# A change to a kernel

A Trainium2 kernel in Tile for eight cores. Each change is traced through the code before it is run; then its result is given, and at the end why.

## The inputs

From the reference program:

~~~python
D_MODEL = 1024
BATCH = 1
SEQ = 128
DEPTH = 4
DEC_BATCH = 1
DEC_SEQ = 512
PAST_LEN = 128
GRID_W = 64
N_MIXERS = 4
N_ATTN = (DEPTH + 3) // 4
N_SGU = (DEPTH + 2) // 4
N_SCONV = (DEPTH + 1) // 4
N_FOURIER = DEPTH // 4
N_HEADS = 16
N_KV_HEADS = 4
HEAD_DIM = 64
Q_PER_KV = N_HEADS // N_KV_HEADS
WINDOW = 128
BLOCK = 128
ROPE_THETA = 10000.0
SGU_CHUNK = 128
SGU_GROUPS = 8
SGU_GROUP_DIM = D_MODEL // SGU_GROUPS
FOURIER_GROUPS = 8
FOURIER_GROUP_DIM = D_MODEL // FOURIER_GROUPS
CONV_W = 3
D_FF = 2816
EPS = 1e-6
NEG_BIG = -1e30
kernel_name = 'hybrid_diffusion_prefix_step'
_drawn_inputs = setup_float32
def setup_float32(seed: int = 0) -> dict:
    key = jax.random.key(0)
    ks = jax.random.split(key, 32)
    D = D_MODEL
    qkv_out = (N_HEADS + 2 * N_KV_HEADS) * HEAD_DIM
    def nrm(k, shape, scale):
        return jax.random.normal(k, shape, jnp.float32) * scale
    return {
        'x_prompt': nrm(ks[0], (BATCH, SEQ, D), 1.0),
        'x_sample': nrm(ks[1], (DEC_BATCH, DEC_SEQ, D), 1.0),
        'cache_k': nrm(ks[2], (DEC_BATCH, N_ATTN, PAST_LEN, N_KV_HEADS, HEAD_DIM), 1.0),
        'cache_v': nrm(ks[3], (DEC_BATCH, N_ATTN, PAST_LEN, N_KV_HEADS, HEAD_DIM), 1.0),
        'c': nrm(ks[4], (DEC_BATCH, D), 1.0),
        'c_ctx': nrm(ks[5], (D,), 1.0),
        'ada_w': nrm(ks[6], (DEPTH, D, 6 * D), 0.5 * D ** -0.5),
        'ada_b': nrm(ks[7], (DEPTH, 6 * D), 0.02),
        'norm_mix_g': 1.0 + nrm(ks[8], (DEPTH, D), 0.02),
        'norm_ffn_g': 1.0 + nrm(ks[9], (DEPTH, D), 0.02),
        'final_g': 1.0 + nrm(ks[10], (D,), 0.02),
        'attn_wqkv': nrm(ks[11], (N_ATTN, D, qkv_out), D ** -0.5),
        'attn_wo': nrm(ks[12], (N_ATTN, N_HEADS * HEAD_DIM, D), (N_HEADS * HEAD_DIM) ** -0.5),
        'attn_sink': nrm(ks[13], (N_ATTN, N_HEADS), 0.5),
        'sgu_w_in': nrm(ks[14], (N_SGU, D, 2 * D), D ** -0.5),
        'sgu_ln_g': 1.0 + nrm(ks[15], (N_SGU, D), 0.02),
        'sgu_w_s': nrm(ks[16], (N_SGU, SGU_GROUPS, SGU_CHUNK, SGU_CHUNK), SGU_CHUNK ** -0.5),
        'sgu_b_s': 1.0 + nrm(ks[17], (N_SGU, SGU_GROUPS, SGU_CHUNK), 0.02),
        'sgu_w_out': nrm(ks[18], (N_SGU, D, D), D ** -0.5),
        'sc_w_in': nrm(ks[19], (N_SCONV, D, 3 * D), D ** -0.5),
        'sc_conv': nrm(ks[20], (N_SCONV, CONV_W, D), CONV_W ** -0.5),
        'sc_w_out': nrm(ks[21], (N_SCONV, D, D), D ** -0.5),
        'fn_w_out': nrm(ks[22], (N_FOURIER, D, D), D ** -0.5),
        'ffn_w_up': nrm(ks[23], (DEPTH, D, 2 * D_FF), D ** -0.5),
        'ffn_conv': nrm(ks[24], (DEPTH, CONV_W, 2 * D_FF), CONV_W ** -0.5),
        'ffn_w_down': nrm(ks[25], (DEPTH, D_FF, D), D_FF ** -0.5),
    }
def setup_float32(seed=0):
    import zlib
    import numpy as np
    out = dict(_drawn_inputs(seed))
    spreads = {}
    factors = {'cache_k': 3.572,
     'cache_v': 2.884,
     'norm_mix_g': 2.983,
     'norm_ffn_g': 4.581,
     'final_g': 8.268,
     'attn_sink': 64.0,
     'sgu_ln_g': 23.505,
     'sgu_b_s': 23.622}
    for name, (base, spread) in spreads.items():
        noise = np.random.default_rng([zlib.crc32(name.encode()), seed]).standard_normal(out[name].shape)
        drawn = base * np.exp(spread * noise) if base else spread * noise
        out[name] = __import__('jax').numpy.asarray(drawn.astype(out[name].dtype))
    for name, factor in factors.items():
        out[name] = (out[name] * factor).astype(out[name].dtype)
    return out
def setup_inputs():
    return {k: jnp.asarray(v).astype(jnp.bfloat16) for k, v in setup_float32(0).items()}
~~~

## The kernel

This version passes the check below. Parts that the changes do not touch are left out, as marked.

~~~python
import numpy as np
import ml_dtypes
import concourse.bass as bass
from concourse import mybir
AL = mybir.AluOpType
AF = mybir.ActivationFunctionType
BF = mybir.dt.bfloat16
F32 = mybir.dt.float32
AX = mybir.AxisListType
MESH = ("core_a", "core_b", "hbm")
GROUPS = [list(range(8))]
W = 644
EPS = 1e-6
def input_shard_spec():
    return {
        "x_prompt": (None, None, MESH),
        "x_sample": (None, None, MESH),
        "cache_k": (None, None, None, ("core_a", "core_b"), None),
        "cache_v": (None, None, None, ("core_a", "core_b"), None),
        "norm_mix_g": (None, MESH),
        "norm_ffn_g": (None, MESH),
        "final_g": (MESH,),
# ... lines 23 to 68 left out
def _col(j):
    return 1 if j == 0 else 131 + 128 * (j - 1)
def _cols(c, cut):
    return ((0, 130), (130, cut), (cut, W))[c]
def _toks(c, cut):
    return ((1, 129), (131, cut), (cut, 643))[c]
def _starts(lo, hi):
    n = -(-(hi - lo) // 128)
    return [lo + 128 * q for q in range(n - 1)] + [hi - 128]
PAD = (129, 130, 643)
TILES = ((0,), (1, 2), (3, 4))
class _Tile:
    def __init__(self, name, shape, dt, cls=None):
        self.name, self.shape, self.dt, self.cls = name, list(shape), dt, cls
        self.real, self.acc, self.uses, self.slot = None, [], 0, None
        self.ids = np.arange(int(np.prod(shape[1:]))).reshape(shape[1:])
        self.esz = 2 if dt == BF else 4
    def __getitem__(self, i):
        return _View(self, (0, self.shape[0]), self.ids, ())[i]
class _View:
    def __init__(self, tile, pr, ids, chain):
        self.tile, self.pr, self.ids, self.chain = tile, pr, ids, chain
    @property
    def shape(self):
        return [self.pr[1] - self.pr[0], *self.ids.shape]
    def __getitem__(self, i):
        if not isinstance(i, tuple):
            i = (i,)
        a, b, _ = i[0].indices(self.pr[1] - self.pr[0])
        return _View(self.tile, (self.pr[0] + a, self.pr[0] + b), self.ids[i[1:]], (*self.chain, ("i", i)))
    def rearrange(self, pat, **kw):
        ids = self.ids.reshape(-1)
        names = pat.split("->")[1].split()[1:]
        if all(n in kw for n in names):
            ids = self.ids.reshape([kw[n] for n in names])
        return _View(self.tile, self.pr, ids, (*self.chain, ("r", pat, kw)))
    def to_broadcast(self, shape):
        return _View(self.tile, self.pr, np.broadcast_to(self.ids, shape[1:]), (*self.chain, ("b", shape)))
# ... lines 107 to 124 left out
def _real(v):
    return v.real() if isinstance(v, _View) else v
class _Op:
    __slots__ = ("eng", "cost", "calls", "deps", "temps", "succ", "prio", "start", "end", "dma", "table", "n", "ins",
                 "paced", "left", "chunk", "cols", "alts", "stage")
class _Engine:
    def __init__(self, rec, eng, real):
        self._rec, self._eng, self._real = rec, eng, real
    def __getattr__(self, name):
        rec, eng, real = self._rec, self._eng, self._real
        def call(*args, **kw):
            outs = [args[0]] if args and "out" not in kw else [kw["out"]]
            if "accum_out" in kw:
                outs.append(kw["accum_out"])
            views = [v for v in (*args, *kw.values()) if isinstance(v, _View)]
            reads = [v for v in views if not any(v is o for o in outs)]
            if name == "matmul" and not kw["start"]:
                reads.append(outs[0])
            rec.add(eng, _cost(eng, name, outs, reads, kw), getattr(real, name), args, kw, outs, reads,
                    table=_TABLE.get(str(kw.get("func")).split(".")[-1]) if eng == "ACT" else None)
        return call
_TABLE = {"Silu": 1, "Gelu_apprx_tanh": 2, "Exp": 3}
def _n(v):
    return v.ids.size
def _cost(eng, name, outs, reads, kw):
    n = max([_n(outs[0])] + [_n(r) for r in reads])
    if eng == "PE":
        return max(25.0, _n(outs[0]) / 1.9)
    if eng == "DVE":
        vs = [v for v in (*outs, *reads) if _n(v) > 2]
        fast = all(v.tile.esz == 2 and v.tile.cls not in ("PS", "PU") for v in vs)
        if name == "scalar_tensor_tensor" or "reduce" in name:
            return 122 + n / 0.96
        if name == "tensor_tensor":
            return 65 + n / (1.92 if fast else 0.96)
        ptr = any(isinstance(kw.get(k), _View) for k in ("scalar1", "scalar2"))
        return (130 if ptr else 65) + n / (3.84 if fast else 0.96)
    if eng == "ACT":
        return 95 + n / 1.4 + 93 * sum(isinstance(kw.get(k), _View) for k in ("bias", "scale")) + (90 if "accum_out" in kw else 0)
    if kw.get("op") == AL.pow:
        return 500 + 80 * n
    return 110 + n * (2.0 if name == "tensor_tensor" else 1.0)
class _Rec:
    LAT = 125.0
    def __init__(self, nc, pool):
        self.nc, self.ops, self.group, self.pool_ = nc, [], None, pool
        self.chunk, self.stage, self.stages = 0, 0, 0
        self.pe = _Engine(self, "PE", nc.tensor)
        self.dve = _Engine(self, "DVE", nc.vector)
        self.act = _Engine(self, "ACT", nc.scalar)
        self.pool = _Engine(self, "POOL", nc.gpsimd)
    def tile(self, name, shape, dt):
        t = _Tile(name, shape, dt)
        t.real = self.pool_.tile(list(shape), dt, name=name)
        return t
    def of_chunk(self, pos):
        def wrap(f):
            def g(*a, **kw):
                was = self.chunk, self.stage
                self.stages += 1
                self.chunk, self.stage = a[pos], self.stages
                f(*a, **kw)
                self.chunk, self.stage = was
            return g
        return wrap
    def temp(self, cls, shape, dt):
        return _Tile(cls, shape, dt, cls)
    def add(self, eng, cost, fn, args, kw, outs, reads, table=None, dma=None, paced=False):
        if self.group is not None and eng == "PE":
            op = self.group
            if op.eng is None:
                op.eng, op.n = "PE", len(self.ops)
                self.ops.append(op)
            op.cost += cost
        else:
            op = self._new(eng, cost)
            op.n = len(self.ops)
            self.ops.append(op)
        op.dma, op.table, op.paced = dma, table, paced
        if eng == "PE":
            op.cols += max(60.0, _n(outs[0])) * (4 if outs[0].tile.cls and reads[0].tile.esz == 4 else 1)
        op.calls.append((fn, args, kw))
        for v, w in [(r, False) for r in reads] + [(o, True) for o in outs]:
            t = v.tile
            mask = np.zeros(t.ids.size, bool)
            mask[v.ids.reshape(-1)] = True
            p0, p1 = v.pr
            keep = []
            for a in t.acc:
                o2, w2, q0, q1, m2 = a
                if (w or w2) and o2 is not op and p0 < q1 and q0 < p1 and (mask & m2).any():
                    op.deps.add(o2)
                    if w and p0 <= q0 and p1 >= q1 and not (m2 & ~mask).any():
                        continue
                if o2 is op and w2 == w and (p0, p1) == (q0, q1):
                    mask |= m2
                    continue
                keep.append(a)
            keep.append((op, w, p0, p1, mask))
            t.acc = keep
            if t.cls and t not in op.temps:
                op.temps.append(t)
                t.uses += 1
        return op
    def either(self, *ways):
        ops, self.ops = self.ops, []
        alts, first = {}, None
        for eng, name, args, kw in ways:
            side = {"DVE": self.dve, "ACT": self.act, "POOL": self.pool}[eng]
            outs = [args[0]] if args and "out" not in kw else [kw["out"]]
            reads = [v for v in (*args, *kw.values()) if isinstance(v, _View) and v is not outs[0]]
            alts[eng] = (_cost(eng, name, outs, reads, kw), [(getattr(side._real, name), args, kw)])
            first = first or (eng, name, args, kw, outs, reads)
        self.ops = ops
        eng, name, args, kw, outs, reads = first
        op = self.add(eng, alts[eng][0], alts[eng][1][0][0], args, kw, outs, reads)
        op.alts = alts
        return op
    def _new(self, eng, cost):
        op = _Op()
        op.eng, op.cost, op.calls, op.deps, op.temps, op.succ = eng, cost, [], set(), [], []
        op.chunk, op.cols, op.alts, op.stage = self.chunk, 0.0, None, self.stage
        op.chunk, op.cols, op.alts, op.stage = self.chunk, 0.0, None, self.stage
        op.dma, op.table, op.ins, op.paced = None, None, None, False
        return op
    def __enter__(self):
        self.group = self._new(None, 0.0)
    def __exit__(self, *a):
        self.group = None
    def draw(self, slots, seed=None, jitter=0.0, lead=(0.0, 0.0, 0.0), recorded=0.0, slack=100.0, backlog=1.0, offs=None):
        ops = self.ops
        rng = np.random.default_rng(seed) if jitter else None
        for o in ops:
            o.succ, o.left = [], len(o.deps)
            o.start = None
        for o in ops:
            for d in o.deps:
                d.succ.append(o)
        for o in reversed(ops):
            span = o.cost + (o.dma[0] + o.dma[1] if o.dma else 0) + self.LAT
            if rng is not None:
                span *= 1 + jitter * rng.standard_normal()
            o.prio = span + max([s.prio for s in o.succ], default=0.0)
        for o in ops:
            o.prio += lead[o.chunk] - recorded * o.n + (offs[o.stage] if offs else 0.0)
        free = {c: [[0.0, i] for i in range(k)] for c, k in slots.items()}
        held, left = {}, {}
        clock = dict.fromkeys(("PE", "DVE", "ACT", "POOL", "SP"), 0.0)
        table, dma = None, 0.0
        TICK, HOT, COLD = 3413.0, 0.513, 0.834
        count = {}
        def pe_run(t, cols, n):
            while cols > 0:
                k = int(t // TICK)
                ns = HOT if count.get(k - 1, 0.0) >= 3100 else COLD
                room = max(1.0, ((k + 1) * TICK - t) / ns)
                c = min(cols, room)
                count[k] = count.get(k, 0.0) + c
                t += c * ns
                cols -= c
            return t
        ready = {e: [] for e in clock}
        for o in ops:
            if not o.left:
                for e in (o.alts or (o.eng,)):
                    ready[e].append((0.0, o))
        order = []
        while len(order) < len(ops):
            best = None
            for e, cand in ready.items():
                if not cand:
                    continue
                t0 = clock[e]
                ests = []
                for i, (r, o) in enumerate(cand):
                    s = max(r, t0)
                    if o.alts:
                        fin = {e2: max(r, clock[e2]) + w[0] + backlog * sum(q.cost for r2, q in ready[e2] if q is not o and r2 <= s and q.prio > o.prio and (not q.alts or q.eng == e2))
                               for e2, w in o.alts.items()}
                        if min(fin.values()) + slack < fin[e]:
                            continue
                    if o.paced:
                        s = max(s, dma - o.dma[0])
                    ok = True
                    for t in o.temps:
                        if id(t) not in held:
                            f = free[t.cls]
                            if not f:
                                ok = False
                                break
                            s = max(s, min(f)[0])
                    if ok:
                        ests.append((s, i, o))
                if not ests:
                    continue
                lo = min(ests, key=lambda q: q[0])[0]
                win = 40.0 if e != "SP" else 0.0
                s, i, o = max((q for q in ests if q[0] <= lo + win), key=lambda q: q[2].prio - (1283 if q[2].table and q[2].table != table else 0))
                if best is None or s < best[0]:
                    best = (s, i, o, e)
            if best is None:
                raise RuntimeError("no place for any temporary: " + str({c: len(f) for c, f in free.items()}))
            s, i, o, e = best
            if o.alts:
                for e2 in o.alts:
                    ready[e2] = [q for q in ready[e2] if q[1] is not o]
                o.eng = e
                o.cost, o.calls = o.alts[e]
            else:
                ready[e].pop(i)
            cost = o.cost
            if o.eng == "PE":
                cost = pe_run(s, o.cols, len(o.calls)) - s
            if o.table and o.table != table:
                cost += 1283
                table = o.table
            o.start, o.end = s, s + cost
            clock[o.eng] = o.end
            done = o.end
            if o.dma:
                lead, dur, tail = o.dma[0], o.dma[1], o.dma[2]
                begin = max(dma, s + lead)
                dma = begin + dur
                done = o.end = begin + dur + tail
            for t in o.temps:
                if id(t) not in held:
                    f = free[t.cls]
                    b = min(f)
                    f.remove(b)
                    held[id(t)], left[id(t)] = b[1], t.uses
                    t.slot = b[1]
                left[id(t)] -= 1
                if not left[id(t)]:
                    free[t.cls].append([done + self.LAT, t.slot])
            for q in o.succ:
                q.left -= 1
                if not q.left:
                    r = max(d.end for d in q.deps) + self.LAT
                    for e2 in (q.alts or (q.eng,)):
                        ready[e2].append((r, q))
            order.append(o)
        self.total = max(o.end for o in ops)
        return order
    def snapshot(self, order):
        return [(o, o.start, o.end, [t.slot for t in o.temps]) for o in order]
    def emit(self, snap, places, tc, dep):
        import bisect
        for o, s, e, sl in snap:
            for t, k in zip(o.temps, sl):
                t.slot = k
                t.real = places[t.cls][k]
            o.start, o.end = s, e
        done = sorted(((o.end, o.n, o) for o, *_ in snap if o.eng != "SP"), key=lambda q: q[:2])
        ends = [q[0] for q in done]
        last = None
        for o, *_ in sorted(snap, key=lambda q: q[1]):
            for fn, args, kw in o.calls:
                o.ins = fn(*[_real(a) for a in args], **{k: _real(v) for k, v in kw.items()})
            if o.paced and o.start > 3000:
                k = bisect.bisect_right(ends, o.start) - 1
                while k >= 0 and (done[k][2].ins is None or done[k][2].eng == "POOL"):
                    k -= 1
                if k >= 0 and done[k][2] is not last:
                    tc.add_manual_dep(o.ins.ins, done[k][2].ins.ins.name, dep, reason="prefetch pace")
def kernel(tc, ins, outs):
    nc = tc.nc
    P = 128
    ins = {k: v[tuple(slice(None) for _ in v.shape)] for k, v in ins.items()}
    outs = [v[tuple(slice(None) for _ in v.shape)] for v in outs]
    small_np, big_np, mine_np = _consts()
    mine_d = nc.inline_tensor(mine_np, name="c_mine")
    small_d = nc.inline_tensor(small_np, name="c_small")
    big_d = nc.inline_tensor(big_np, name="c_big")
    R = _Rec(nc, None)
    T, V, A, G = R.pe, R.dve, R.act, R.pool
    from contextlib import ExitStack
    with ExitStack() as ctx:
        wp = ctx.enter_context(tc.sbuf_pool(name="wp", bufs=1))
        pm = ctx.enter_context(tc.psum_pool(name="pm", bufs=1))
        R.pool_ = wp
        DEP = mybir.DependencyInfo(mybir.DependencyClass.Sync, mybir.DependencyReason.DATA)
        pid = nc.sync.partition_id()
        c128 = pid * 128
        def wt(shape, name, dt=BF):
            return R.tile(name, shape, dt)
        def load(dst, src, eng="SP", rate=None, lead=1300):
            run = dst.shape[-1] * dst.tile.esz
            if rate is None:
                rate = 332.0 if run >= 512 else 0.7 * run
            nbytes = (dst.shape[0] * _n(dst)) * dst.tile.esz
            R.add(eng, 60, nc.sync.dma_start if eng == "SP" else nc.scalar.dma_start, (), dict(out=dst, in_=src),
                  [dst], [], dma=(lead, max(60.0, nbytes / rate), 1500), paced=True)
        xrow = wt([P, 5, P], "xrow")
        load(xrow[:, 0], ins["x_prompt"][0])
# ... lines 419 to 445 left out
        def store(dst, src):
            R.add("SP", 60, nc.sync.dma_start, (), dict(out=dst, in_=src), [], [src], dma=(1300, src.shape[0] * _n(src) * 2 / (332.0 if src.shape[-1] >= 256 or len(src.shape) == 2 else 90.0), 500))
        def wdyn(dst, src, off, n):
            for k in (0, 4):
                load(dst[:, k:k + 4], src.rearrange("(k p) f -> p k f", p=P)[:, k:k + 4, bass.ds(off, n)])
        def wsq(dst, src):
            for k in (0, 4):
                load(dst[:, k:k + 4], src.rearrange("(k p) f -> p k f", p=P)[:, k:k + 4])
# ... lines 454 to 456 left out
        def load_ada(l, ii):
            for i in ii:
                wdyn(ada[l][:, :, i, :], ins["ada_w"][l], c128 + 1024 * i, 128)
        def load_ada_own(l):
            for k in range(8):
                load(ada[l][:, k].rearrange("p i f -> p (i f)"),
                     ins["ada_w"][l].rearrange("(k p) f -> p k f", p=P)[:, k, bass.ds(pid * 768, 768)])
        mine = wt([P, 96], "mine")
        load(mine[:], mine_d[bass.ds(pid * 96, 96)].partition_broadcast(P))
        def load_ffn(l):
            for k2 in range(0, 8, 2):
                for gu in range(2):
                    load(wup[l][:, k2:k2 + 2, gu, :],
                         ins["ffn_w_up"][l].rearrange("(k p) f -> p k f", p=P)[:, k2:k2 + 2, bass.ds(pid * 352 + 2816 * gu, 352)])
            for j in range(3):
                n = 128 if j < 2 else 96
                load(wdn[l][0:n, j, :], ins["ffn_w_down"][l][128 * j:128 * j + n])
# ... lines 474 to 519 left out
                wdyn(wsu[:], ins["sgu_w_in"][0], c128, 128)
                load(wsr[:], ins["sgu_w_s"][0, 0])
                load(bsb[:], ins["sgu_b_s"][0, 0].partition_broadcast(P))
            elif l == 2:
                for i in (2, 1, 0):
                    wdyn(wsc[:, :, i, :], ins["sc_w_in"][0], c128 + 1024 * i, 128)
            if l == 1:
                wsq(wso[:], ins["sgu_w_out"][0])
            elif l == 2:
                wsq(wsco[:], ins["sc_w_out"][0])
            else:
                wsq(wfn[:], ins["fn_w_out"][0])
            load_ffn(l)
        x = wt([P, W], "x", F32)
        hown = wt([P, W], "hown", BF)
        mid = wt([P, W], "mid", BF)
        rb = [wt([P, W], "rb%d" % i, BF) for i in range(2)]
        def pads(t, v):
            for sl in (t[:, 0:130:129], t[:, 130:644:513]):
                G.memset(sl, v)
        pads(hown, 0.0)
        pads(mid, 0.0)
        for r in rb:
            pads(r, -1.0)
        WIDTHS = (130, 258, 260)
        CH = "PAB"
        hh_ = [wt([P, 8, n], "h" + c, BF) for c, n in zip(CH, WIDTHS)]
        mm_ = [wt([P, 8, n], "m" + c, BF) for c, n in zip(CH, WIDTHS)]
        ds_ = [wt([P, 8, n], "ds" + c, BF) for c, n in zip(CH, WIDTHS)]
        dr_ = [wt([P, 8, n], "dr" + c, BF) for c, n in zip(CH, WIDTHS)]
        sa_ = [wt([P, 8, 4], "sa" + c, F32) for c in CH]
        so_ = [wt([P, 4], "so" + c, F32) for c in CH]
        rs_ = [wt([P, 4], "rs" + c, F32) for c in CH]
        sgo = [wt([P, 6], "sgo" + c, F32) for c in CH]
        sga = [wt([P, 8, 6], "sga" + c, F32) for c in CH]
        kvo = wt([P, P], "kvo", BF)
        kva = wt([P, 8, P], "kva", BF)
        kT = wt([P, W], "kT", BF)
        yo = kT[:, 0:640].rearrange("p (j f) -> p j f", j=5, f=P)
        ya = wt([P, 5, 8, P], "ya", BF)
        zt = [wt([P, W], "z%d" % t, BF) for t in range(6)]
        hid = wt([P, 3, W], "hid", BF)
        bi = wt([P, 6, 3], "bi", F32)
        ones_f = wt([P, P], "ones_f", F32)
        G.memset(ones_f[:], 1.0)
        mhalf = wt([P, 5], "mhalf", F32)
        G.memset(mhalf[:], -0.5)
        amo = wt([P, 6, 2], "amo", F32)
        ama = wt([P, 8, 12], "ama", F32)
        shared = [*hh_, *mm_, *dr_, *sa_, *sga, kva, ya, ama]
        cc = ctx.enter_context(tc.collective(replica_groups=GROUPS, shared_outs=[t.real[:] for t in shared], sems=90))
        sem_i = [0]
        def exch(dst, src, **kw):
            s = cc.sems[sem_i[0]]
            sem_i[0] += 1
            def go(d, m):
                inc = cc.remote_dma_broadcast_einops(d, m, remote_sem=s, **kw)
                cc.wait_inc(s, inc, acquire=[d])
            nbytes = _n(dst) * dst.tile.esz
            R.add("POOL", 60, go, (dst, src), {}, [dst], [src], dma=(500, max(34.0, nbytes / 2.81), 450))
        def gather(dst, src):
            exch(dst, src, repeat="R p f -> S p R f")
        def ps(dt=F32):
            return R.temp("PS", [P, 512], F32)
        def copy(out, in_, *more):
            R.either(("ACT", "copy", (out, in_), {}), ("DVE", "tensor_copy", (out, in_), {}), *[(e, "tensor_copy", (out, in_), {}) for e in more])
        def scaled(out, in_, g):
            R.either(("DVE", "tensor_scalar", (), dict(out=out, in0=in_, scalar1=g, scalar2=None, op0=AL.mult)),
                     ("ACT", "activation", (), dict(out=out, in_=in_, func=AF.Copy, scale=g)))
        def shifted(out, in_, g):
            R.either(("ACT", "activation", (), dict(out=out, in_=in_, func=AF.Identity, bias=g)),
                     ("DVE", "tensor_scalar", (), dict(out=out, in0=in_, scalar1=g, scalar2=None, op0=AL.add)))
        def sbtt(out, a, b, op):
            kw = dict(out=out, in0=a, in1=b, op=op)
            R.either(("DVE", "tensor_tensor", (), kw), ("POOL", "tensor_tensor", (), kw))
        def tT(n=520):
            return R.temp("T", [P, n], BF)
        def tF():
            return R.temp("F", [P, 512], F32)
        def tS(n=8):
            return R.temp("S", [P, n], F32)
        def tD():
            return R.temp("D", [P, P], BF)
        def tr(out, a, idn):
            T.matmul(out, a, idn, start=True, stop=True)
        ptr = ps()
        tr(ptr[:, 0:16], crow[:], ident[0:16, 0:16])
        csf = wt([P, 16], "csf", F32)
        A.activation(out=csf[:], in_=ptr[:, 0:16], func=AF.Silu)
        csil = wt([P, 4, 8], "csil")
        V.tensor_copy(csil[:, 0:2].rearrange("p c k -> p (c k)"), csf[:])
        V.tensor_tensor(out=csil[:, 2:4].rearrange("p c k -> p (c k)"), in0=csf[:], in1=csil[:, 0:2].rearrange("p c k -> p (c k)"), op=AL.subtract)
        for j in range(5):
            pt = ps()
            tr(pt[:, 0:128], xrow[:, j], ident)
            copy(x[:, _col(j):_col(j) + 128], pt[:, 0:128])
        pv = ps()
        tr(pv[:, 0:32], rows[:], ident[0:32, 0:32])
        vec = wt([P, 40], "vec", F32)
        V.tensor_copy(vec[:, 0:32], pv[:, 0:32])
        g32 = wt([P, 9], "g32", F32)
        V.tensor_scalar_mul(g32[:, 0:8], vec[:, 24:32], 32.0)
        pv2 = ps()
        tr(pv2[:, 0:32], rows2[:], ident[0:32, 0:32])
        V.tensor_copy(vec[:, 32:37], pv2[:, 0:5])
        V.tensor_scalar_mul(g32[:, 8:9], vec[:, 32:33], 32.0)
        nsink = wt([P, 2], "nsink", F32)
        V.tensor_scalar_mul(nsink[:], sinkb_bf[:], -8.0)
        sink8 = wt([P, 2], "sink8")
        V.tensor_scalar_mul(sink8[:], sinkb_bf[:], 8.0)
        oz = wt([P, 192], "oz")
        G.memset(oz[:, 0:64], 0.0)
        G.memset(oz[:, 128:192], 0.0)
        G.memset(oz[:, 64:128], 1.0)
        mods = wt([P, 4, 6, 2], "mods", F32)
        A1 = wt([P, 4, 2, 2], "A1", F32)
        cvw = wt([P, 6, 4, 3], "cvw", F32)
        nsw = wt([P, 6, 4], "nsw", F32)
        def conv_weights():
            pt = ps()
            tr(pt[:, 0:72], rowc[:], ident[0:72, 0:72])
            V.tensor_copy(cvw[:].rearrange("p a b c -> p (a b c)"), pt[:, 0:72])
            V.tensor_reduce(out=nsw[:].rearrange("p a b -> p (a b)"), in_=cvw[:].rearrange("p a b c -> p (a b) c"),
                                    axis=AX.X, op=AL.add, negate=True)
        def do_ada(l, ii):
            pa = R.temp("PS", [P, 6, 4], F32)
            for i in ii:
                with R:
                    for k in range(8):
                        T.matmul(pa[:, i, :], ada[l][:, k, i, :], csil[:, :, k], start=(k == 0), stop=(k == 7))
            lo, hi = min(ii), max(ii) + 1
            for cd in range(2):
                V.tensor_tensor(out=mods[:, l, lo:hi, cd], in0=pa[:, lo:hi, cd], in1=vec[:, 6 * l + lo:6 * l + hi], op=AL.add)
            V.tensor_tensor(out=mods[:, l, lo:hi, :], in0=mods[:, l, lo:hi, :], in1=pa[:, lo:hi, 2:4], op=AL.add)
            for i in ii:
                if i in (1, 4):
                    n = i // 3
                    V.tensor_scalar(out=A1[:, l, n, :], in0=mods[:, l, i, :], scalar1=1.0,
                                            scalar2=g32[:, 4 * n + l:4 * n + l + 1], op0=AL.add, op1=AL.mult)
        def do_ada_own(l):
            pa = R.temp("PS", [P, 6, 4], F32)
            for i in range(6):
                with R:
                    for k in range(8):
                        T.matmul(pa[:, i, :], ada[l][:, k, i, :], csil[:, :, k], start=(k == 0), stop=(k == 7))
            V.tensor_copy(amo[:], pa[:, :, 0:2])
            V.tensor_tensor(out=amo[:], in0=amo[:], in1=pa[:, :, 2:4], op=AL.add)
            gather(ama[:], amo[:].rearrange("p a b -> p (a b)"))
            pick = R.temp("E", [P, P], F32)
            V.tensor_tensor(out=pick[:, 0:96], in0=ama[:].rearrange("p a b -> p (a b)"), in1=mine[:], op=AL.mult)
            V.reduce_sum(mods[:, l], pick[:, 0:96].rearrange("p (t b c) -> p t c b", t=6, b=8, c=2), axis=AX.X)
            for cd in range(2):
                V.tensor_tensor(out=mods[:, l, :, cd], in0=mods[:, l, :, cd], in1=vec[:, 6 * l:6 * l + 6], op=AL.add)
            for n in range(2):
                V.tensor_scalar(out=A1[:, l, n, :], in0=mods[:, l, 1 + 3 * n, :], scalar1=1.0,
                                scalar2=g32[:, 4 * n + l:4 * n + l + 1], op0=AL.add, op1=AL.mult)
        def rms(c, nt):
            gather(sa_[c][:, :, 0:nt], so_[c][:, 0:nt])
            tot = tS(4)
            V.reduce_sum(tot[:, 0:nt], sa_[c][:, :, 0:nt].rearrange("p r t -> p t r"), axis=AX.X)
            G.tensor_tensor(out=rs_[c][:, 0:nt], in0=tot[:, 0:nt], in1=mhalf[:, 0:nt], op=AL.pow)
            return rs_[c]
        def stats(c, lo, hi):
            st = _starts(lo, hi)
            sq = tT(520)
            A.activation(out=sq[:, 0:hi - lo], in_=x[:, lo:hi], func=AF.Square)
            p1 = ps()
            with R:
                for q, s in enumerate(st):
                    T.matmul(p1[:, q:q + 1], sq[:, s - lo:s - lo + 128], ones[:, 0:1], start=True, stop=True)
            V.tensor_scalar_add(so_[c][:, 0:len(st)], p1[:, 0:len(st)], 128.0 * EPS)
            return st, rms(c, len(st))
        def spread(st, rs, fine=False):
            pb = ps()
            mats = []
            for q, s in enumerate(st):
                dg = R.temp("E", [P, P], F32) if fine else tD()
                scaled(dg[:], ident, rs[:, q:q + 1])
                mats.append((pb[:, s - st[0]:s - st[0] + 128], dg))
            with R:
                for o, dg in mats:
                    T.matmul(o, ones_f[:] if fine else ones, dg[:], start=True, stop=True)
            return pb
        @R.of_chunk(2)
        def norm_full(l, n, c, cut, send):
            (a, b), (lo, hi), cd = _cols(c, cut), _toks(c, cut), min(c, 1)
            if l == 0:
                st = _starts(lo, hi)
                for q, j in enumerate(TILES[c]):
                    sq = tD()
                    A.activation(out=sq[:], in_=xrow[:, j], func=AF.Square, accum_out=so_[c][:, q:q + 1])
                V.tensor_scalar_add(so_[c][:, 0:len(st)], so_[c][:, 0:len(st)], 128.0 * EPS)
                rs = rms(c, len(st))
            else:
                st, rs = stats(c, lo, hi)
            pb = spread(st, rs, fine=(l == 0))
# ... lines 716 to 719 left out
            if send:
                gather(hh_[c][:, :, 0:b - a], hown[:, a:b])
        @R.of_chunk(2)
        def norm_scaled(l, n, c, cut):
            (a, b), (lo, hi), cd = _cols(c, cut), _toks(c, cut), min(c, 1)
            pad = hown[:, 0:130:129] if c == 0 else hown[:, PAD[c]:PAD[c] + 1]
            G.tensor_copy(pad, mods[:, l, 3 * n, cd:cd + 1].to_broadcast([P, pad.shape[1]]))
            scaled(hown[:, lo:hi], x[:, lo:hi], A1[:, l, n, cd:cd + 1])
            gather(hh_[c][:, :, 0:b - a], hown[:, a:b])
            st, rs = stats(c, lo, hi)
            pb = spread(st, rs)
            copy(rb[(2 * l + n) % 2][:, lo:hi], pb[:, 0:hi - lo])
        def proj(lhs, h, n, lo=0, cls="PS"):
            t = R.temp(cls, [P, 512], F32)
            with R:
                for k in range(8):
                    m = lhs(k)
                    T.matmul(t[0:m.shape[-1], 0:n], m, h[:, k, lo:lo + n], start=(k == 0), stop=(k == 7))
            return t
        def add_x(t, off, lo, hi, g):
            V.scalar_tensor_tensor(out=x[:, lo:hi], in0=t[:, off:off + hi - lo], scalar=g, in1=x[:, lo:hi], op0=AL.mult, op1=AL.add)
        def conv(out, z, wv, lo, hi, bias=None, act0=False, pw=128):
            n = hi - lo
            t1 = tT(400)
            if bias is None:
                scaled(t1[0:pw, 0:n], z[0:pw, lo:hi], wv[1])
            else:
                R.either(("ACT", "activation", (), dict(out=t1[0:pw, 0:n], in_=z[0:pw, lo:hi], func=AF.Identity, scale=wv[1], bias=bias)),
                         ("DVE", "tensor_scalar", (), dict(out=t1[0:pw, 0:n], in0=z[0:pw, lo:hi], scalar1=wv[1], scalar2=bias, op0=AL.mult, op1=AL.add)))
            t2 = tT(400)
            if act0:
                t0 = tT(400)
                scaled(t0[0:pw, 0:n], z[0:pw, lo - 1:hi - 1], wv[0])
                sbtt(t2[0:pw, 0:n], t0[0:pw, 0:n], t1[0:pw, 0:n], AL.add)
            else:
                V.scalar_tensor_tensor(out=t2[0:pw, 0:n], in0=z[0:pw, lo - 1:hi - 1], scalar=wv[0], in1=t1[0:pw, 0:n], op0=AL.mult, op1=AL.add)
            V.scalar_tensor_tensor(out=out, in0=z[0:pw, lo + 1:hi + 1], scalar=wv[2], in1=t2[0:pw, 0:n], op0=AL.mult, op1=AL.add)
        def ffn_up(l, c, cut):
# ... lines 758 to 761 left out
            for step in range(6):
# ... lines 763 to 766 left out
                wd_ = 128 if j < 2 else 96
                u = proj(lambda k: wup[l][:, k, gu, 128 * j:128 * j + wd_], hh_[c], b - a, cls="PU")
                z = zt[t][0:wd_]
                V.tensor_tensor(out=z[:, a:b], in0=u[0:wd_, 0:b - a], in1=r[0:wd_, a:b], op=AL.mult)
# ... lines 771 to 780 left out
        def ffn_down(l, c, ca, cb):
            n = cb - ca
            for m in range(8):
                t = ps()
                with R:
                    for j in range(3):
                        kk = 128 if j < 2 else 96
                        T.matmul(t[:, 0:n], wdn[l][0:kk, j, m * 128:(m + 1) * 128], hid[0:kk, j, ca:cb],
                                 start=(j == 0), stop=(j == 2))
                copy(ds_[c][:, m, 0:n], t[:, 0:n])
            exch(dr_[c][:, :, 0:n], ds_[c][:, :, 0:n], rearrange="R p S f -> S p R f")
        def ffn_sum(l, c, ca, cb):
            n = cb - ca
            t = ps()
            with R:
                for r in range(8):
                    T.matmul(t[:, 0:n], ident, dr_[c][:, r, 0:n], start=(r == 0), stop=(r == 7))
            add_x(t, 0, ca, cb, mods[:, l, 5, min(c, 1):min(c, 1) + 1])
        do_ada(0, (1, 0))
        for c in (1, 2, 0):
# ... lines 801 to 810 left out
        def qkv(c):
            h, (a, b), (lo, hi) = hh_[c], _cols(c, 387), _toks(c, 387)
            m = hi - lo
            for dst, wm in ((kT, lambda k: wk[:, k].rearrange("p a b -> p (a b)")), (qT, lambda k: wq[:, k, :])):
                R.stages += 1
                R.stage = R.stages
                u = proj(wm, h, m, lo - a)
                if c == 0:
                    copy(dst[:, 1:129], u[:, 0:m])
                    continue
                raw = tT(400)
                copy(raw[:, 0:m], u[:, 0:m])
# ... lines 823 to 841 left out
        def attend(j):
# ... lines 843 to 849 left out
            for hh in range(2):
# ... lines 851 to 863 left out
                V.reduce_max(mx[:, 0:1], s[:, 0:nk], axis=AX.X)
                V.tensor_scalar(out=mx[:, 1:2], in0=mx[:, 0:1], scalar1=-1.0, scalar2=nsink[:, hh:hh + 1], op0=AL.mult, op1=AL.min)
                dg = tD()
                scaled(dg[:], ident, mx[:, 1:2])
                sT = ps()
                blocks = [kT[r0:r0 + 64, _col(t):_col(t) + 128] for t in kb] + ([ckT[r0:r0 + 64, :]] if j else [])
                with R:
                    for q, kk in enumerate(blocks):
                        T.matmul(sT[:, 128 * q:128 * q + 128], kk, qq, start=(q == 0), stop=False)
                    for q, t in enumerate(kb):
                        if t != j and j:
                            T.matmul(sT[:, 128 * q:128 * q + 128], ident, mnext if t < j else mprev, start=False, stop=False)
                    for q in range(len(blocks)):
# ... lines 877 to 885 left out
                with R:
                    for q, t in enumerate(vt):
                        T.matmul(po[:, 0:128], vz[:, t, vo:vo + 128], pts[:, 128 * q:128 * q + 128], start=(hh == 0 and q == 0), stop=False)
                    for q, t in enumerate(vt):
                        T.matmul(po[:, 128:256], oz[:, vo:vo + 128], pts[:, 128 * q:128 * q + 128], start=False, stop=False)
# ... lines 891 to 895 left out
        def send_mid(c, cut):
            a, b = _cols(c, cut)
            gather(mm_[c][:, :, 0:b - a], mid[:, a:b])
        wsT = wt([P, P], "wsT")
        bim = wt([P, 3, 3], "bim", F32)
# ... lines 901 to 903 left out
        def sgu_init():
            ptr = ps()
            tr(ptr[:, 0:128], wsr[:], ident)
            V.tensor_copy(wsT[:], ptr[:, 0:128])
        @R.of_chunk(0)
        def sgu_in(c):
            (a, b), (lo, hi) = _cols(c, 387), _toks(c, 387)
            h, r, cd, pc = hh_[c], rb[0], min(c, 1), PAD[c]
            if c < 2:
                pv_ = ps()
# ... lines 914 to 928 left out
            n2 = 2 * len(TILES[c])
            gather(sga[c][:, :, 0:n2], sgo[c][:, 0:n2])
            u = proj(lambda k: wsu[:, k, :], h, b - a, cls="PU")
            tu = tT(400)
            V.tensor_tensor(out=tu[:, 0:b - a], in0=u[:, 0:b - a], in1=r[:, a:b], op=AL.mult)
# ... lines 934 to 936 left out
        def sgu_mix(c):
            nt = len(TILES[c])
            st = tS(6)
            V.reduce_sum(st[:, 0:2 * nt], sga[c][:, :, 0:2 * nt].rearrange("p r t -> p t r"), axis=AX.X)
            V.tensor_scalar_mul(st[:, 0:2 * nt], st[:, 0:2 * nt], 1.0 / 1024)
            va = tS(8)
            V.tensor_tensor(out=va[:, 0:nt], in0=st[:, 0:2 * nt:2], in1=st[:, 0:2 * nt:2], op=AL.mult)
            V.tensor_tensor(out=va[:, 0:nt], in0=st[:, 1:2 * nt:2], in1=va[:, 0:nt], op=AL.subtract)
            V.tensor_scalar(out=va[:, 0:nt], in0=va[:, 0:nt], scalar1=0.0, scalar2=EPS, op0=AL.max, op1=AL.add)
            G.tensor_tensor(out=va[:, 4:4 + nt], in0=va[:, 0:nt], in1=mhalf[:, 0:nt], op=AL.pow)
            for q, j in enumerate(TILES[c]):
# ... lines 948 to 959 left out
        def sconv(c):
            (a, b), (lo, hi), pc = _cols(c, 386), _toks(c, 386), PAD[c]
            ca, cb = (1, 129) if c == 0 else (131, 385) if c == 1 else (385, 643)
            h, n, r = hh_[c], b - a, rb[0]
            t = {}
            for i in (2, 1, 0):
                u = proj(lambda k: wsc[:, k, i, :], h, n, cls="PU")
                if i == 0:
                    o = bg[:, a:b]
# ... lines 969 to 983 left out
        def fourier_ch(tiles):
            for j in tiles:
                t = ps()
                T.matmul(t[:, 0:256], hown[:, _col(j):_col(j) + 128], csc, start=True, stop=True)
                copy(gf[:, j], t[:, 0:256])
        def fourier_prompt():
            t = ps()
            T.matmul(t[:, 0:128], gf[:, 0, 0:128], cpm, start=True, stop=False)
            T.matmul(t[:, 0:128], gf[:, 0, 128:256], spm, start=False, stop=True)
            copy(mid[:, 1:129], t[:, 0:128])
        def fourier_tok(lo, hi):
            t = ps()
            with R:
                for j in range(4):
                    for s in range(2):
                        T.matmul(t[:, 0:hi - lo], gf[:, 1 + j, 128 * s:128 * s + 128], dft[:, j, s, lo:hi],
                                 start=(j == 0 and s == 0), stop=(j == 3 and s == 1))
            copy(mid[:, 131 + lo:131 + hi], t[:, 0:hi - lo])
        @R.of_chunk(0)
        def final(c):
            lo, hi = _toks(c, 387)
            yt = tT(520)
            scaled(yt[:, 0:hi - lo], x[:, lo:hi], g32[:, 8:9])
            st, rs = stats(c, lo, hi)
            for q, j in enumerate(TILES[c]):
                pt = ps()
                tr(pt[:, 0:128], yt[:, 128 * q:128 * q + 128], ident)
                scaled(yo[:, j, :], pt[:, 0:128], rs[:, q:q + 1])
                gather(ya[:, j], yo[:, j])
                dst = outs[0][0] if j == 0 else outs[1][0][128 * (j - 1):128 * j]
                store(dst, ya[:, j].rearrange("p r f -> p (r f)"))
        wout = [wo, wso, wsco, wfn]
        cut = [388, 387, 385, 388]
        @R.of_chunk(1)
        def mix_out(l, c):
            (a, b), (lo, hi), cd = _cols(c, cut[l]), _toks(c, cut[l]), min(c, 1)
            t = proj(lambda k: wout[l][:, k, :], mm_[c], b - a)
            add_x(t, lo - a, lo, hi, mods[:, l, 2, cd:cd + 1])
            norm_scaled(l, 1, c, cut[l])
        @R.of_chunk(1)
        def up(l, c):
            ffn_up(l, c, cut[l])
        @R.of_chunk(1)
        def down(l, c):
            ffn_down(l, c, *_toks(c, cut[l] - 1))
        @R.of_chunk(1)
        def total(l, c):
            ffn_sum(l, c, *_toks(c, cut[l] - 1))
            if l < 2:
                norm_scaled(l + 1, 0, c, cut[l] - 1)
            elif l == 2:
                norm_full(3, 0, c, cut[l] - 1, False)
            else:
                final(c)
# ... lines 1038 to 1042 left out
        R.chunk = 0
# ... lines 1044 to 1048 left out
        send_mid(0, 388)
        gather(kva[:], kvo[:])
        for t in range(2):
            store(outs[2 + t][0, 0], kva[:, 0:8:2, 64 * t:64 * t + 64])
        mix_out(0, 1)
        mix_out(0, 2)
# ... lines 1055 to 1085 left out
        down(1, 0)
        mix_out(2, 1)
        total(1, 2)
        up(2, 1)
        total(1, 0)
        prefetch(3)
        sconv(2)
        down(2, 1)
        sconv(0)
        for j in range(4):
            load(dft[:, j], big_d[:, :].rearrange("p (j s f) -> p j s f", j=4, s=2)[:, j])
        mix_out(2, 2)
        do_ada_own(3)
        mix_out(2, 0)
        up(2, 2)
        total(2, 1)
        R.chunk = 1
        fourier_ch((1,))
        down(2, 2)
        up(2, 0)
        down(2, 0)
        total(2, 2)
        R.chunk = 2
        fourier_ch((2, 3, 4))
        total(2, 0)
        R.chunk = 0
        fourier_ch((0,))
        fourier_prompt()
        send_mid(0, 388)
        R.chunk = 1
        fourier_tok(0, 257)
        send_mid(1, 388)
        R.chunk = 2
        fourier_tok(257, 512)
        send_mid(2, 388)
        mix_out(3, 0)
        up(3, 0)
        mix_out(3, 1)
        mix_out(3, 2)
        up(3, 1)
        down(3, 0)
        down(3, 1)
        up(3, 2)
        total(3, 0)
        total(3, 1)
        down(3, 2)
        total(3, 2)
        slots = {"PS": 4, "PU": 4, "T": 18, "F": 3, "F2": 2, "E": 4, "D": 8, "S": 24}
        order = R.draw(slots, seed=2, jitter=0.05, recorded=20.0, lead=(0.0, 0.0, 0.0))
        snap = R.snapshot(order)
        geo = {"T": ([P, 520], BF), "F": ([P, 512], F32), "F2": ([P, 512], F32), "E": ([P, P], F32), "D": ([P, P], BF), "S": ([P, 8], F32)}
        places = {c: [wp.tile(sh, dt, name="%s%d" % (c, i)) for i in range(slots[c])] for c, (sh, dt) in geo.items()}
        for c in ("PS", "PU"):
            places[c] = [pm.tile([P, 512], F32, name="%s%d" % (c, i)) for i in range(slots[c])]
        ctx.enter_context(tc.manual_schedule())
        R.emit(snap, places, tc, DEP)
~~~

## The check

Each version is built for the chip and then run in the instruction-level simulator with its race detector on. The run must end, and the outputs must be finite and agree with the reference within bounds. A version can fail by a data race, a semaphore race, a deadlock, NaN or inf, wrong values, a read of memory that it has not written, or a refusal by the build. The simulator fills memory that was never written with NaN and refuses most reads of bytes that still belong to an earlier tile. Tile gives a tile its slot at its first write; tiles of one tag take their slots in the order in which the code first writes them, while other ready work may be reordered; a deadlock over slots is found when the kernel is built. The race detector takes semaphore waits and drains, with what follows from them, as order. Queue order serves between TensorE's matmuls and transposes, except in the row-tile case below; on another engine it does not order a compute instruction's write after an earlier compute instruction's read, whatever the distance. It also counts as data races, when nothing orders them, two engines on one PSUM bank and 32-partition quadrant, reads included; two matmuls from different row tiles of one tiling mode into one bank and quadrant; and two Pool instructions in which different Q7 cores both read or both write the same 16 partitions, the cores being counted from each operand's start partition. A wait on an engine's compute instruction covers its earlier compute instructions. Most reads of SBUF or PSUM bytes last written under another tensor's name are refused, padding included.

## Change 1, to the kernel above

~~~diff
--- before.py
+++ after.py
@@ -288,13 +288,23 @@
             if not o.left:
                 for e in (o.alts or (o.eng,)):
                     ready[e].append((0.0, o))
-        order = []
+        order, pick = [], None
         while len(order) < len(ops):
             best = None
-            for e, cand in ready.items():
-                if not cand:
+            for e in sorted(ready, key=clock.get):
+                cand = ready[e]
+                t0 = clock[e]
+                if not cand or (best is not None and t0 >= best[0]):
                     continue
-                t0 = clock[e]
+                if e == "SP":
+                    if pick is None:
+                        lo = max(t0, dma - 1300, min(q[0] for q in cand))
+                        pick = max((q for q in cand if q[0] <= lo), key=lambda q: q[1].prio)
+                    r, o = pick
+                    s = max(r, t0, dma - o.dma[0]) if o.paced else max(r, t0)
+                    if best is None or s < best[0]:
+                        best = (s, cand.index(pick), o, e)
+                    continue
                 ests = []
                 for i, (r, o) in enumerate(cand):
                     s = max(r, t0)
@@ -325,6 +335,8 @@
             if best is None:
                 raise RuntimeError("no place for any temporary: " + str({c: len(f) for c, f in free.items()}))
             s, i, o, e = best
+            if e == "SP":
+                pick = None
             if o.alts:
                 for e2 in o.alts:
                     ready[e2] = [q for q in ready[e2] if q[1] is not o]
@@ -344,6 +356,7 @@
             if o.dma:
                 lead, dur, tail = o.dma[0], o.dma[1], o.dma[2]
                 begin = max(dma, s + lead)
+                pick = None
                 dma = begin + dur
                 done = o.end = begin + dur + tail
             for t in o.temps:
@@ -362,6 +375,8 @@
                     r = max(d.end for d in q.deps) + self.LAT
                     for e2 in (q.alts or (q.eng,)):
                         ready[e2].append((r, q))
+                        if e2 == "SP":
+                            pick = None
             order.append(o)
         self.total = max(o.end for o in ops)
         return order
@@ -1131,7 +1146,14 @@
         down(3, 2)
         total(3, 2)
         slots = {"PS": 4, "PU": 4, "T": 18, "F": 3, "F2": 2, "E": 4, "D": 8, "S": 24}
-        order = R.draw(slots, seed=2, jitter=0.05, recorded=20.0, lead=(0.0, 0.0, 0.0))
+        HINTS = [0, -34249, 0, 0, 0, 0, 0, 0, 0, 0, 0, 0, 0, 0, 0, 0, 0, 0, 0, 0, 0, 0, 0, 0, 0, 0, 0, 0, 0,
+                0, 0, 0, 0, 6143, 0, 0, 0, 0, 0, 0, 0, 0, 0, 0, 0, 0, 0, 0, 0, 0, 0, 0, 0, 0, 0, 0, 0, 0, 0,
+                0, 7945, 0, 0, 0, 0, 0, 0, -6217, 0, 0, 0, 0, 0, 0, 0, 0, 0, 0, 0, 0, 0, 0, 0, 0, 0, 0, 2005,
+                0, 0, 0, 0, 0, 0, 0, 0, 0, 0, 0, 0, -1795, 0, 0, 0, 0, 0, 0, 0, 0, 0, 0, 0, 0, 0, 2263, 0, 0,
+                0, 0, -765, 0, 0, 0, 0, 0, 0, 0, 0, 0, 2493, 0, 0, 0, 0, 0, 0, 0, 0, -2020, 0, 0, 0, 0, 0, 0,
+                0, 0, 0, 0, 0, 0, 0, 0, 0, 0, 0, 0, 0, 0, 0, 0, 0, 0, 0, 0, 0, 0, 0, 0, 0, 0, 0, 0, 0, 0, 0,
+                0, 0, 0, 4577, 0, 0, 0, 0, 0, 0, 0, 0, 0, 0, 0, 0]
+        order = R.draw(slots, seed=147134, jitter=0.5, recorded=20.0, offs=HINTS)
         snap = R.snapshot(order)
         geo = {"T": ([P, 520], BF), "F": ([P, 512], F32), "F2": ([P, 512], F32), "E": ([P, P], F32), "D": ([P, P], BF), "S": ([P, 8], F32)}
         places = {c: [wp.tile(sh, dt, name="%s%d" % (c, i)) for i in range(slots[c])] for c, (sh, dt) in geo.items()}
~~~

### Trace

1. The hunks in order.
 - Hunk 1, in `draw`: engines are visited in order of `clock`, an engine whose clock is at or past the best start is skipped, and SP gets its own branch caching a choice in `pick`.
 - Hunk 2: `pick = None` when an SP op is taken.
 - Hunk 3: `pick = None` whenever any op with `dma` moves the modelled DMA clock.
 - Hunk 4: `pick = None` when a new op joins `ready["SP"]`.
 - Hunk 5: a `HINTS` list passed as `offs`, seed 147134, jitter 0.5, and `lead` left at its default.
 No tile, shape, slot count, bank, semaphore count or instruction operand changes. What can change is emission order, the slot index of each temporary, the engine chosen for each `either` op, and the pacing edges.

2. Is the SP branch well formed? On the first trip `clock["SP"]` is 0, `dma` is 0.0 and the root loads have r = 0.0. Then `lo = max(0, -1300, 0) = 0`, and every load with r ≤ 0 is a candidate. The highest `prio` wins, with `s = max(0, 0, 0 - 1300) = 0`. In general `lo` is at least the smallest r, so the inner `max` never sees an empty sequence. `cand.index(pick)` compares (float, op) tuples by equality; `_Op` defines no `__eq__`, so only the same op matches, and no ordering of ops is attempted.

3. Can `pick` go stale, so that `cand.index` raises or one op issues twice? It depends on `clock["SP"]`, `dma` and the ready list. The SP clock and removals from the list change only when an SP op is taken, reset by `if e == "SP": pick = None`. `dma` changes in the `if o.dma` block, which resets it; that covers the Pool `exch` ops and any load on ACT. Additions reset it under `if e2 == "SP"`. The rebuild `ready[e2] = [q for q in ...]` runs only for engines in `o.alts`, and `either` maps just DVE, ACT and POOL. The cache therefore always matches its inputs.

4. Does skipping the temporaries test on SP lose a slot allocation? `load` writes destinations and `store` reads `kva` or `ya`, all made by `wt` with `cls` None; only a tile with `t.cls` enters `op.temps`. SP ops in the printed lines carry no temporaries. A store is not paced, and its start is `max(r, t0)`, as the general path computes.

5. Does the skip `t0 >= best[0]` drop the engine that should go first? Every start on an engine is at least its clock, so a skipped engine could at best tie. If `best` is still None nothing is skipped, so the RuntimeError still means that no engine can place anything. Iterating over `sorted(ready, key=clock.get)` makes a list first, so the later rebinding in `ready` is harmless.

6. Can the new order place a consumer before its producer? `r = max(d.end for d in q.deps) + self.LAT`, and `q.left` reaches 0 only after all deps are scheduled. A dependent's start therefore lies at least 125 ns after the end of each dependency. `emit` sorts by start, so RAW, WAR and WAW edges seen by `add` keep their order whatever `prio` says. Jitter 0.5 can make an individual `span` negative, which only reorders ops that are already ready.

7. Temporaries: could a new tenant of a PS slot be emitted before an old reader? The slot returns with `done + self.LAT` of the last-scheduled user, while another user may end later. That user was scheduled earlier; the engine choice takes the least start and the window lets a start exceed the least by at most 40 ns, so its start is below the new writer's, which carries 125 ns more. The new tenant is emitted after it, and Tile, seeing the same place tile, adds the waits. Example: bank `PS0` read by ACT `copy` and then taken by a matmul gets a dependency on that copy.

8. Accumulation groups under reordering: `proj`, `ffn_down`, `ffn_sum` and each `attend` batch sit inside `with R`, so each is one op with contiguous matmuls. In `attend` the columns 128:256 start with `start=False`, relying on the bits cleared by the first `start` into `po[:, 0:128]`, which is earlier in the same group. The second `hh` batch has `start=False`, so `reads.append(outs[0])` ties it to the first. The two bare matmuls of `fourier_prompt` are two ops, tied the same way, and their bank stays held in between. The Trainium skill says a first matmul clears a whole bank's bits. In `do_ada_own` six groups share a bank, but each is complete before the next starts, and cleared bits leave finished sums intact.

9. Bank conflicts: every PS and PU place is `[P, 512]` fp32, 2048 bytes, one whole bank; 4 + 4 = 8 banks. Two live temporaries never share one, and within one tile Tile serialises engines. No new pair of engines meets.

10. `either` ops: the engine may now differ. The choices were already listed: PSUM sources go to ACT or DVE, and `sbtt` gives Pool only SBUF operands. `copy(..., *more)` could name Pool, but every printed call leaves `more` empty; calls in left-out lines cannot be checked. Pool operands in `sbtt` start at partition 0, so its Q7 cores keep to their own partitions.

11. Cross-core exchanges: `sem_i` advances in `exch`, outside `go`, so semaphore numbers follow the order of the `exch` calls in the code, not emission order. All eight cores run one deterministic program, hence agree. Each exchange has its own semaphore, and their count against `sems=90` is unchanged. Could a fast core overwrite `ama` or `hh_` on a slower one? For `hh_` the next send needs `mm_` or `dr_` data the peer makes after its reads. `ama` lacks so direct a data path: the local edge orders a core's own read first, while the peer side rests on `remote_dma_broadcast_einops` and its acquire, whose body is not printed. The Trainium skill does not describe that call; no fault can be read from the lines.

12. Is `offs[o.stage]` in range? The list has near 200 entries. Printed decorators and `R.stages += 1` give roughly a hundred stages; more may come from `ffn_up` steps and `attend`, which are left out. The deciding lines are not shown, so an IndexError can neither be shown nor excluded. A list ending in a run of zeros after 4577 looks sized to a stage count.

13. Pacing edges: the target must be already emitted, since `done[k][2].ins is None` is skipped, and its end is at or before the load's start. New start times keep these edges pointing backwards in emission order, so they add no cycle. Pool waits likewise follow their senders in one order on all cores.

14. Weighing: the diff changes only a legal list order, with dependencies, slots and groups held by `deps`, `free` and the sort by start. The riskiest changed access is the reuse of a temporary place by a new tenant, closed by `free[t.cls].append([done + self.LAT, t.slot])` and Tile's tracking of the place. The remaining doubts are the unseen stage count, which would stop the build, and the exchange's unseen protection of `ama`. The forecast is a pass.

Verdict before the run: it passes the check (chance of passing: 88 in 100).

### Result

The version failed with a data race.

~~~text
concourse.bass_interp.WorkerRaceCondition: Worker process crashed during simulation: 1 (exit code 1), 2 (exit code 1), 3 (exit code 1), 4 (exit code 1), 5 (exit code 1), 6 (exit code 1), 7 (exit code 1)
Worker 1 raised bass_rust.RaceCondition: Multi-core race on ama_175: prior op issued by core 0, current op issued by core 2 (detected on core 0)
WRITE(ama_175) without proper synchronization with prior op READ(ama_175) which is core 0 DVE instruction #165, but this WRITE is only synchronized with core 0 DVE instructions through #164.
Prior Instruction I-1328 : DVE TensorTensor wait:S[DMAHOSTGEN1_88]>=80 out=[dt.float32@E2_221_set:[[128, 128], [1, 96]]] in=[dt.float32@ama_175_set:[[96, 128], [1, 96]], dt.bfloat16@mine_113_set:[[96, 128], [1, 96]]] op=AluOpType.mult  update:S[DVE_88]++1 layer=timed_kernel
Current Instruction I-1437 :  PL RemoteDMABroadcastHostgenTriggerAnt wait:S[DVE_88]>=178 out=[dt.float32@ama_175_set:[[96, 128], [1, 96]]] in=[dt.float32@amo_174_set:[[12, 128], [1, 12]]] contiguous_bytes=48 remote_sem=157 remote_sem_name=collective_56_88 local_sem_update=SyncUpdate(sync_type='semaphore', id=203, ant_name='DMAHOSTGEN1_88', update_mode='sem-add-imm', update_value=16, update_reg=None) src_stride_d=0 src_stride_i=262144 src_stride_j=0 dst_stride_s=48 dst_stride_i=262144 dst_stride_j=0 dim_i=128 dim_j=1 dst_shared=False cce=0 cce_dtype=0 replica_group_size=8 port_peer_only=False   [cut]
Prior Instruction Traceback:
File "kernel.py", line 1163, in kernel
R.emit(snap, places, tc, DEP)
File "kernel.py", line 397, in emit
o.ins = fn(*[_real(a) for a in args], **{k: _real(v) for k, v in kw.items()})
Current Instruction Traceback:
File "kernel.py", line 1163, in kernel
R.emit(snap, places, tc, DEP)
~~~

## Trying a fix

Step 11 doubted `ama` and dismissed it. Core 0's I-1328, DVE instruction #165, reads `ama_175` for `pick`; core 2's I-1437 writes core 0's `ama_175` and is ordered only after core 0's #164. Its wait `S[DVE_88]>=178` concerns core 2's own DVE. The message is cut. Every `do_ada_own` sends into the same `ama`. `R.add` and `cc.wait_inc` order a core's own accesses; a send needs only `ada[l]`, `csil` and local buffers, nothing showing that peers finished `pick`. The new `R.draw` arguments, `HINTS`, seed and jitter, likely moved a later send before any exchange carried that proof. A repair needs peer ordering or separate destinations. One destination per layer needs no handshake and keeps the schedule. `hh_`, `mm_`, `dr_` and `sa_` are rewritten after peer data that depends on their reads; printed `kva` and `ya` have one round.

~~~diff
--- before.py
+++ after.py
@@ -581,6 +581,6 @@
         G.memset(mhalf[:], -0.5)
         amo = wt([P, 6, 2], "amo", F32)
-        ama = wt([P, 8, 12], "ama", F32)
-        shared = [*hh_, *mm_, *dr_, *sa_, *sga, kva, ya, ama]
+        ama = [wt([P, 8, 12], "ama%d" % i, F32) for i in range(3)]
+        shared = [*hh_, *mm_, *dr_, *sa_, *sga, kva, ya, *ama]
         cc = ctx.enter_context(tc.collective(replica_groups=GROUPS, shared_outs=[t.real[:] for t in shared], sems=90))
         sem_i = [0]
@@ -680,7 +680,7 @@
             V.tensor_copy(amo[:], pa[:, :, 0:2])
             V.tensor_tensor(out=amo[:], in0=amo[:], in1=pa[:, :, 2:4], op=AL.add)
-            gather(ama[:], amo[:].rearrange("p a b -> p (a b)"))
+            gather(ama[l - 1][:], amo[:].rearrange("p a b -> p (a b)"))
             pick = R.temp("E", [P, P], F32)
-            V.tensor_tensor(out=pick[:, 0:96], in0=ama[:].rearrange("p a b -> p (a b)"), in1=mine[:], op=AL.mult)
+            V.tensor_tensor(out=pick[:, 0:96], in0=ama[l - 1][:].rearrange("p a b -> p (a b)"), in1=mine[:], op=AL.mult)
             V.reduce_sum(mods[:, l], pick[:, 0:96].rearrange("p (t b c) -> p t c b", t=6, b=8, c=2), axis=AX.X)
             for cd in range(2):
~~~

Layers 1 to 3 each receive into their own tile, written once, so no later send can meet an unread value. Semaphore count and values stay; the removed false dependencies may shift the drawn order slightly. The cost is two tiles of 384 bytes per partition, 768 in all, and the left-out tiles hide how much SBUF is free. Another race behind this one is possible, though the other reused exchange buffers have a data path back from their readers. A pass is likely. Chance of passing: 80 in 100.

The patched version passed the check.

The run confirms that separate `ama` tiles remove the reported race; the patched version was not run on a chip. The patch cures the fault, keeps the whole change and gives up 768 bytes per partition. "Layers 1 to 3" guesses at left-out calls; the printed lines show only `do_ada_own(3)`.

## Why change 1 failed

The rule, from the message, is that a remote write must be ordered after the target core's read. `wait_inc` does not supply this: it delays this core's later uses of its acquired buffers.

The passing kernel had the same single `ama`. Its order likely put an exchange made after the peer's read ahead of the next send.

On a chip, harm is neither shown nor excluded by the printed code or message.

The trace in hindsight. Step 11 went wrong. It asked the right question, admitted that `ama` "lacks so direct a data path", and then closed on the unprinted body of `remote_dma_broadcast_einops` and its acquire. It assumed these might protect a peer, but `cc.wait_inc(s, inc, acquire=[d])` names only the local view. Safety depended on schedule position, which step 1 had said was changing.

Step 6's kept order is true for one core only, so step 14's "legal list order" did not hold between cores. Step 13's "Pool waits likewise follow their senders" is false: `wait_inc` by default executes nothing on Pool. Step 14 then named temporary reuse as the riskiest access, although `ama` was. Step 12's index worry is settled: the run reached `emit`, and the patched version kept `HINTS` and passed.

To carry over. When a change only reorders a multi-core kernel, check each landing buffer that is reused: before it sends, the next sender must have waited, directly or through other cores, for data or a signal that depends on each target core's last read of that buffer. A local dependency on the sender's own copy does not give that.
